# A change to a kernel

A Trainium2 kernel in Tile. Each change is traced through the code before it is run; then its result is given, and at the end why.

## The inputs

From the reference program:

~~~python
D_MODEL = 1024
BATCH = 1
SEQ = 256
DEPTH = 1
N_ATTN_HEADS = 8
HEAD_DIM = 64
D_ATTN = N_ATTN_HEADS * HEAD_DIM
MOBA_BLOCK = 256
MOBA_TOPK = 3
Q_CHUNK = 16
N_BUCKETS = 32
MAX_EXACT = N_BUCKETS // 2
MAX_DISTANCE = 128
D_LRU = D_MODEL // 2
N_LRU_BLOCKS = 8
LRU_BLOCK = D_LRU // N_LRU_BLOCKS
LRU_CONV_W = 4
LRU_C = 8.0
D_MIX = D_ATTN + D_LRU
D_IN_PROJ = 3 * D_ATTN + 2 * D_LRU
D_FF = 2816
FFN_CONV_W = 3
RMS_EPS = 1e-6
DEPTH_2 = 2
GRID_W = 64
NA_HEADS = 16
NA_HEAD_DIM = D_MODEL // NA_HEADS
NA_WIN_H = 8
NA_WIN_W = 16
MLA_HEADS = 16
MLA_Q_LORA = D_MODEL // 4
MLA_KV_LORA = D_MODEL // 8
MLA_NOPE = 64
MLA_ROPE = 32
MLA_V = 64
ROPE_THETA = 10000.0
Q_BLOCK = 128
FFN_DIM = 2816
N_EXPERTS = 8
TOP_K = 2
EXPERT_DIM = 1792
NORM_EPS = 1e-6
_drawn_inputs = setup_inputs
def setup_inputs(seed=0):
    out = dict(first_inputs(seed))
    for name, value in second_inputs(seed + 1).items():
        if name != "x":
            out[name + "_2"] = value
    return out
def setup_inputs(seed=0):
    import zlib
    import numpy as np
    out = dict(_drawn_inputs(seed))
    spreads = {}
    factors = {'b_r': 8.0,
     'b_i': 8.0,
     'b_conv_ffn': 3.061,
     'b_ada_2': 3.505,
     'na_rpb_2': 8.0,
     'mla_q_norm_2': 8.0,
     'mla_w_uq_2': 3.033,
     'mla_kv_norm_2': 8.0,
     'final_norm_2': 5.568}
    for name, (base, spread) in spreads.items():
        noise = np.random.default_rng([zlib.crc32(name.encode()), seed]).standard_normal(out[name].shape)
        drawn = base * np.exp(spread * noise) if base else spread * noise
        out[name] = __import__('jax').numpy.asarray(drawn.astype(out[name].dtype))
    for name, factor in factors.items():
        out[name] = (out[name] * factor).astype(out[name].dtype)
    return out
~~~

## The kernel

This version passes the check below. Parts that the changes do not touch are left out, as marked.

~~~python
import math
from contextlib import ExitStack, contextmanager
import numpy as np
import concourse.bass as bass
import concourse.tile as tile
from concourse import mybir
from concourse._compat import with_exitstack
F32 = mybir.dt.float32
F32R = mybir.dt.float32r
I32 = mybir.dt.int32
U32 = mybir.dt.uint32
AF = mybir.ActivationFunctionType
OP = mybir.AluOpType
AX = mybir.AxisListType
PSUM = bass.MemoryType.PSUM
DRAM = bass.MemoryType.DRAM
S, D = 256, 1024
KD = D // 128
# ... lines 19 to 23 left out
class Stream:
    def __init__(self, tc, hp, lp, bufs, pool, slots):
        self.tc, self.nc, self.hp, self.lp, self.bufs = tc, tc.nc, hp, lp, bufs
# ... lines 27 to 34 left out
        self.first = 0
        self.fences, self.fenced = (), 0
    def behind(self, *fences):
        self.fences, self.fenced = fences, 12
# ... lines 39 to 41 left out
        self.chunks.append(dict(tag=self.tag, dmas=dmas, tile=None, left=0))
        return len(self.chunks) - 1
    def add(self, items):
# ... lines 45 to 110 left out
    def next(self, hold=0):
        while True:
            self.ahead(hold)
            if self.pos >= self.done:
                self.prep()
            it = self.items[self.pos]
            self.pos += 1
            if it[0] == "f":
                it[2](it[3])
            self.popped += it[4]
            if it[0] == "w":
                return it[3]
    def flush(self):
        while self.pos < len(self.items) and self.items[self.pos][0] != "w":
            if self.pos >= self.done:
                self.prep()
            it = self.items[self.pos]
            self.pos += 1
            if it[0] == "f":
                it[2](it[3])
            self.popped += it[4]
# ... lines 132 to 141 left out
def consts():
# ... lines 143 to 148 left out
    row, col = (t // 64).astype(np.float32), (t % 64).astype(np.float32)
# ... lines 150 to 153 left out
def model(ctx: ExitStack, tc: tile.TileContext, A, out, cap=128):
    nc = tc.nc
    V, SC, PE, GP, SP = nc.vector, nc.scalar, nc.tensor, nc.gpsimd, nc.sync
    pool = lambda name, bufs=1, **k: ctx.enter_context(tc.tile_pool(name=name, bufs=bufs, **k))
    cst = pool("cst")
    bcp = pool("bcp", 3)
    accp = pool("accp", 1)
    sh = pool("sh", 2)
    wk = pool("wk", 2)
    sm = pool("sm", 4)
    r1 = pool("r1", 4)
# ... lines 165 to 170 left out
    def pa():
        return psA.tile([128, 512], F32, name="pa")
# ... lines 173 to 177 left out
    def pbc():
        flip[0] ^= 1
        return pb() if flip[0] else pc()
# ... lines 181 to 185 left out
    def bcast(src):
        t = bcp.tile([128, D], F32, name="bc")
        SC.dma_start(t, rows(src, D))
        return t
    W = Stream(tc, hp, lp, 6, r1, 4)
    def kview(w):
        return w.rearrange("(k p) n -> p k n", p=128)
    def plan_cols(w, c0, n):
        res = []
        for b in range(0, n, 256):
            v = kview(w)[:, :, c0 + b:c0 + b + 256]
            c = W.chunk(lambda t, v=v: [(t.rearrange("p (k n) -> p k n", k=8), v)])
# ... lines 198 to 200 left out
    def plan_two(w, c0, c1):
        a, b = plan_cols(w, c0, 256), plan_cols(w, c1, 256)
        return [a[0], b[0], a[1], b[1]]
    def plan_rows(w, n, c0=0, nk=2, per=1):
        v = kview(w)[:, :, c0:c0 + n]
        res = []
        for k0 in range(0, v.shape[1], nk):
            c = W.chunk(lambda t, k0=k0: [(t[:, :nk * n].rearrange("p (k n) -> p k n", k=nk), v[:, k0:k0 + nk])])
# ... lines 209 to 222 stand in the diff
        index = i
        res = []
        def step(k, raw):
            if k == 0:
                ada_acc[0] = (late_pool[-1] if is_late else accp).tile([128, D], F32, name="acc")
                V.tensor_scalar(ada_acc[0], raw, cact[:, 0:1], None, OP.mult)
            else:
                V.scalar_tensor_tensor(ada_acc[0], raw, cact[:, k:k + 1], ada_acc[0], op0=OP.mult, op1=OP.add)
        for c0 in range(0, KD, 2):
            c = W.chunk(lambda t, c0=c0: [(t.rearrange("p (k n) -> p k n", k=2), src[:, c0:c0 + 2])])
            for k in range(2):
                res.append(("a", c, lambda t, k=k: t[:, k * D:(k + 1) * D], lambda raw, kk=c0 + k: step(kk, raw)))
# ... lines 235 to 253 stand in the diff
                V.tensor_copy(mo_col[layer, index], col)
            if (layer, index) in ((0, 0), (0, 3), (1, 0)):
                ada_shift[layer, index] = pair(sh, [KD, 128], "shift")
                split_to(*ada_shift[layer, index], ps[0:KD, 0:128])
                return
            row = sm.tile([KD, 128], F32, name="row")
            V.tensor_copy(row, ps[0:KD, 0:128])
            SP.dma_start(dr_ada[layer * 6 + index].rearrange("(k n) -> k n", k=KD), row)
        res.append(("f", before, after))
        return res
    def plan_ffn(w_up, w_down, c_a, c_b):
        ups, dns = [], plan_rows(w_down, D)
# ... lines 266 to 268 left out
        for j in range(24):
            seq += ups[2 * j:2 * j + 2]
            if j >= 2:
                seq.append(dns[j - 2])
# ... lines 273 to 295 left out
    def phase(tag, make, adas=()):
        W.tag = tag
        ws = make()
# ... lines 299 to 315 left out
    def plan_mla():
# ... lines 317 to 321 left out
        for g0 in (0, 2):
            c = W.chunk(lambda t, g0=g0: [(t[:, :1536].rearrange("p (k n) -> p k n", k=2),
# ... lines 324 to 326 left out
        return (down + [("w", c_kv, lambda t: kv3(t, 64)), ("w", c_kv, lambda t: kv3(t, 0), lambda: wnope[0])]
                + uq + plan_rows(A["mla_w_o_2"][0], D))
    phase("mla", plan_mla)
    plan_moe(W)
    epsc = cst.tile([128, 1], F32, name="epsc")
    GP.memset(epsc, EPS)
    xres = cst.tile([128, 2, D], F32, name="xres")
    xin = A["x"][0].rearrange("(t p) d -> p t d", p=128)
    for t in range(2):
        SP.dma_start(xres[:, t], xin[:, t])
    def bcast(src):
        t = bcp.tile([128, D], F32, name="bc")
        SP.dma_start(t, rows(src, D))
        return t
    def ada(layer, i):
        return bcast(dr_ada[layer * 6 + i])
    SC.activation(sm.tile([128, 1], F32, name="warm"), epsc, AF.Sqrt)
    g_pre_mix = bcast(A["g_pre_mix"])
    W.load()
    jp = cst.tile([128, 128], I32, name="jp")
    GP.iota(jp, pattern=[[1, 128]], base=0, channel_multiplier=-1)
    ident = cst.tile([128, 128], F32, name="ident")
# ... lines 349 to 354 stand in the diff
    GP.memset(vrow, 0.0)
    fl = lambda ap, n: bass.AP(tensor=ap.tensor, offset=ap.offset, ap=[[128, n], [1, 128]])
    r = 0
    for name, n in (("w_conv_lru", 16), ("b_conv_lru", 4), ("b_r", 4), ("b_i", 4), ("lam", 4), ("c_2", 8)):
        GP.dma_start(vrow[r:r + n, 0], fl(A[name], n))
        r += n
    wcf = A["w_conv_ffn"]
    GP.dma_start(vrow[0:88, 1], fl(wcf, 88))
    GP.dma_start(vrow[0:44, 2], bass.AP(tensor=wcf.tensor, offset=wcf.offset + 88 * 128, ap=[[128, 44], [1, 128]]))
    GP.dma_start(vrow[0:96, 3], fl(A["b_ada_2"], 96))
    GP.dma_start(vrow[44:88, 2], fl(A["b_conv_ffn"], 44))
    vcol = cst.tile([128, 4, 96], F32, name="vcol")
    def small_vectors():
        for i, n in ((0, 40), (1, 88), (2, 88), (3, 96)):
            ps = pc()
            PE.transpose(ps[:, 0:n], vrow[0:n, i], ident[0:n, 0:n])
            V.tensor_copy(vcol[:, i, 0:n], ps[:, 0:n])
        SC.activation(cact, vcol[:, 0, 32:40], AF.Silu)
    cact = cst.tile([128, KD], F32, name="cact")
    @contextmanager
    def in_order(*engines):
        cur = nc.cur_bb
        last = cur.bb.instructions[-1]
        yield
        traced = cur.bb.instructions
        start = next(k for k in reversed(range(len(traced))) if traced[k] is last) + 1
        prev = {}
        for i in traced[start:]:
            if i.engine in [e.engine for e in engines]:
                if i.engine in prev:
                    tc.add_manual_dep(i, prev[i.engine], mybir.DependencyInfo(
                        mybir.DependencyClass.NoSync, mybir.DependencyReason.DATA), reason="in_order")
                prev[i.engine] = i.name
    def proj(ps, hT):
        hi, lo = (w.rearrange("p (k n) -> p k n", k=8) for w in W.next())
        for n, (w, x) in enumerate(((hi, hT[0]), (lo, hT[0]), (hi, hT[1]))):
            for k in range(KD):
                PE.matmul(ps, lhsT=w[:, k], rhs=x[:, k], start=n + k == 0, stop=n == 2 and k == KD - 1)
    def tokmm(acc, xT, k, w, first, last, ts=(0, 1), halves=2, n=512, o=0):
        for t in ts:
            xh, xl = (x[:, k, t * 128:(t + 1) * 128] for x in xT)
            ws = [[y[:, o + j * n:o + (j + 1) * n] for y in w] for j in range(halves)]
            for j in range(halves):
                PE.matmul(acc[t][j][:, :n], lhsT=xh, rhs=ws[j][0], start=first, stop=False)
                PE.matmul(acc[t][j][:, :n], lhsT=xh, rhs=ws[j][1], start=False, stop=False)
            for j in range(halves):
                PE.matmul(acc[t][j][:, :n], lhsT=xl, rhs=ws[j][0], start=False, stop=last)
    def warm(f=AF.Sqrt):
# ... lines 403 to 408 stand in the diff
        e = epsc
        if more is not None:
# ... lines 411 to 417 stand in the diff
            V.tensor_scalar(q, ss, -0.5 / n, -0.5 * EPS, OP.mult, OP.add)
# ... lines 419 to 425 stand in the diff
        return ss
    def split_to(hi, lo, src, scale=None):
        if scale is None:
            return SC.copy(hi, src), V.tensor_sub(lo, src, hi.bitcast(F32))
        else:
            SC.activation(hi, src, AF.Copy, scale=scale)
            V.scalar_tensor_tensor(lo, src, scale, hi.bitcast(F32), op0=OP.mult, op1=OP.subtract)
    def pair(p, shape, name):
        return (p.tile(shape, F32R, name=name + "h"), p.tile(shape, F32R, name=name + "l"))
    ssx = {}
    def square(t, j, again=False):
        if "junk" not in ssx:
            ssx["junk"] = cst.tile([128, 512], F32, name="junk")
        if j == 0 and not again:
            ssx[t] = sm.tile([128, 2], F32, name="ssx")
        SC.activation(ssx["junk"], xres[:, t, j * 512:(j + 1) * 512], AF.Square, accum_out=ssx[t][:, j:j + 1])
    def norm_r(t):
        return rsqrt(ssx[t][:, 1:2], D, ssx[t][:, 0:1])
    def norm_rows(t, scale, shift=None, r=None):
        r = norm_r(t) if r is None else r
        h = wk.tile([128, D], F32, name="h")
        for j in range(2):
            sl = slice(j * 512, (j + 1) * 512)
            V.scalar_tensor_tensor(h[:, sl], xres[:, t, sl], r, scale[:, sl], op0=OP.mult, op1=OP.mult)
# ... lines 450 to 455 stand in the diff
            for b in range(2):
                ps = pbc().rearrange("p (j n) -> p j n", j=4)
                if shift is not None:
                    for i, x in enumerate(shift):
                        PE.matmul(ps, lhsT=x, rhs=identr[:, b * 4:b * 4 + 4, None].to_broadcast([KD, 4, 128]),
                                  start=i == 0, stop=False)
                for j in range(4):
                    k = b * 4 + j
                    if shift is None:
                        PE.transpose(ps[:, j], h[:, k * 128:(k + 1) * 128], ident)
                    else:
                        PE.matmul(ps[:, j], lhsT=h[:, k * 128:(k + 1) * 128], rhs=ident, start=False, stop=j == 3,
                                  is_transpose=True)
                hi, lo = (x[:, b * 4:b * 4 + 4, t * 128:(t + 1) * 128] for x in hT)
                fs = SC.copy(hi, ps)
# ... lines 471 to 496 stand in the diff
            for j in range(2):
                sl = slice(j * 512, (j + 1) * 512)
                V.tensor_mul(tmp[:, sl], acc[t][j], g[:, sl])
                V.tensor_add(xres[:, t, sl], xres[:, t, sl], tmp[:, sl])
                square(t, j)
        return f
    def accs():
        return [[pa(), pa()], [pa(), pa()]]
    def out_proj(oT, resid, more=0):
        acc = accs()
        ws = []
        warm()
        for k in range(KD):
            w = W.next(hold=len(ws) + (more if k >= KD - 3 else 0))
            if k < KD - 3:
# ... lines 512 to 520 stand in the diff
        mx = sm.tile([128, 2], F32, name="mx")[:, :n]
        sums = sm.tile([128, 2], F32, name="sums")[:, :n]
        for i in range(n):
            if biases is not None:
                V.tensor_tensor_reduce(Ps[i], srcs[i], biases[i], scale=1.0, scalar=-3.0e38, op0=OP.add, op1=OP.max,
                                       accum_out=mx[:, i:i + 1])
            else:
                V.tensor_reduce(mx[:, i:i + 1], srcs[i], axis=AX.X, op=OP.max)
        V.tensor_scalar(mx, mx, -scale, None, OP.mult)
        for i in range(n):
            SC.activation(Ps[i], srcs[i] if biases is None else Ps[i], AF.Exp, bias=mx[:, i:i + 1], scale=scale,
                          accum_out=sums[:, i:i + 1])
        V.reciprocal(sums, sums)
        for i in range(n):
            V.tensor_scalar(Ps[i], Ps[i], sums[:, i:i + 1], None, OP.mult)
    def back(x, n):
        return x.rearrange("p (m n) -> p m n", n=n)[:, :, ::-1]
    def turn_P(P, pt, causal, rev):
        for h in range(2):
            ps = pbc()
            p3 = ps.rearrange("p (k t n) -> p k t n", k=2, t=2)
            for kt in range(2):
                for t in range(2):
                    if not (causal and kt > t):
                        PE.transpose(p3[:, kt, t], P[:, t, h, kt * 128:(kt + 1) * 128], ident)
# ... lines 546 to 552 left out
        ps = pbc()
# ... lines 554 to 559 left out
    def attention(n, prepare, scores, softmax, v, oT, p, causal=False, rev=0, between={}, lead=1):
# ... lines 561 to 576 left out
        PE.matmul(ps, lhsT=qh, rhs=kh, start=True, stop=False)
        PE.matmul(ps, lhsT=qh, rhs=kl, start=False, stop=False)
        PE.matmul(ps, lhsT=ql, rhs=kh, start=False, stop=True)
    def qk_proj(p, hT, kpads, rev, qs=None):
        def f(i):
            ps = pbc()
            proj(ps[:, :256], hT)
            q = pair(p, [128, 256], "q") if qs is None else qs[i % len(qs)]
            if rev:
                split_to(*(x.rearrange("p (m n) -> p m n", n=rev) for x in q), back(ps[:, :256], rev), scale=0.125)
            else:
                split_to(*q, ps[:, :256], scale=0.125)
            ps = pbc()
            proj(ps[:, :256], hT)
            kp = kpads[i % len(kpads)]
            for h in range(2):
                sl = slice(h * 64, h * 64 + 64)
                split_to(kp[0][sl, h], kp[1][sl, h], ps[sl, :256])
            return q, kp
# ... lines 596 to 606 left out
    def fill_na(neg):
        SP.dma_start(bass.AP(tensor=dr_na.tensor, offset=dr_na.offset, ap=[[3584, 128], [448, 8], [1, 448]]),
                     neg[:, None, :].to_broadcast([128, 8, 448]))
        rpb = A["na_rpb_2"]
        for d in range(7):
            SP.dma_start(bass.AP(tensor=dr_na.tensor, offset=dr_na.offset + 8 * 7168 + d * 64,
                                 ap=[[7169, 49], [448, 16], [1, 16]]),
                         bass.AP(tensor=rpb.tensor, offset=rpb.offset + (d + 4) * 31 + 7, ap=[[0, 49], [465, 16], [1, 16]]))
        for c in [*range(8), *range(57, 64)]:
            st = min(max(c - 8, 0), 48)
            SP.dma_start(bass.AP(tensor=dr_na.tensor, offset=dr_na.offset + c * 7168 + st, ap=[[448, 16], [64, 7], [1, 16]]),
                         bass.AP(tensor=rpb.tensor, offset=rpb.offset + 4 * 31 + st - c + 15, ap=[[465, 16], [31, 7], [1, 16]]))
    def ffn(hT, p, act, resid, mid=None):
        acc = accs()
        f = {}
        last = []
        for j in range(24):
            if j == 20 and mid:
                mid()
            if j < 22:
                ps = [pbc(), pbc()]
                for u in range(2):
                    proj(ps[u][:, :256], hT)
                f[j] = pair(p, [128, 256], "f")
                act(j, ps[0][:, :256], ps[1][:, :256], f[j])
                if j == 21:
                    warm()
            if j >= 2:
                w = W.next(hold=len(last))
                fj = [x.rearrange("p (o n) -> p o n", o=1) for x in f.pop(j - 2)]
                if j < 22:
# ... lines 638 to 651 stand in the diff
        xc, rg, ig, gel, av = (p.tile([128, 4, S], F32, name=x) for x in ("xc", "rg", "ig", "gel", "av"))
        with ExitStack() as ph2:
            q = ph2.enter_context(tc.tile_pool(name="lru0", bufs=1))
            bd = q.tile([128, 4, 2, 128], F32, name="bd")
            GP.memset(bd, 0.0)
            for g, name in enumerate(("w_r", "w_i")):
                wv = A[name][0].rearrange("(i u) c d -> u c i d", u=2)
                for u in range(2):
                    GP.dma_start(bd[u * 64:u * 64 + 64, :, g, u * 64:u * 64 + 64], wv[u])
# ... lines 661 to 663 left out
            GP.memset(t5, 0.0)
            GP.memset(rb, 0.0)
            GP.dma_start(t5[0:32], A["c_t5"])
            GP.dma_start(rb[0:32], A["rel_bias"])
            GP.dma_start(cm, A["c_causal"])
            for t in range(2):
                for j in range(2):
                    square(t, j)
            norm_T(hT, g_pre_mix)
            for i in range(4):
                ps = pb()
                proj(ps[:, :256], hT)
# ... lines 676 to 741 left out
        both = []
        between = {0: lru_gain, 1: lambda: [lru_scan(i) for i in (0, 1)], 2: lambda: [lru_scan(i) for i in (2, 3)],
                   3: lru_out}
        with ExitStack() as ph2:
# ... lines 746 to 748 left out
            def load_T(i):
                if i < 4:
                    Ts[i] = q.tile([128, 2, 256], F32, name="T")
                    SP.dma_start(Ts[i], bass.AP(tensor=dr_t5.tensor, offset=dr_t5.offset + 2 * i * 384,
# ... lines 753 to 755 left out
            k3 = wk.tile([128, 2, 2, 256], F32R, name="h")
            kpads.append((k3[:, 0], k3[:, 1]))
            for x in kpads[2]:
                for h in range(2):
                    GP.memset(x[64 - h * 64:128 - h * 64, h].bitcast(F32), 0.0)
            q3 = wk.tile([128, 4, 256], F32R, name="h")
            qs = [pair(q, [128, 256], "q") for _ in range(2)] + [(q3[:, 0], q3[:, 1])]
            def scores(i, qk):
                (qh, ql), (kh, kl) = qk
                p0, p1 = pa(), pa()
# ... lines 766 to 770 left out
            def softmax(i, sc, P):
                load_T(i + 1)
                softmax_rows([P[:, 0, h, 0:128] for h in range(2)], [sc[0][:, h * 128:(h + 1) * 128] for h in range(2)],
                             [Ts[i][:, h, 128:256] for h in range(2)], 1.0)
                softmax_rows([P[:, 1, h] for h in range(2)], [sc[1][:, h * 256:(h + 1) * 256] for h in range(2)],
                             [Ts[i][:, h] for h in range(2)], 1.0)
            attention(4, qk_proj(q, hT, kpads, 128, qs), scores, softmax, v, mT, q, causal=True, rev=128,
# ... lines 778 to 784 stand in the diff
        p3 = ph.enter_context(tc.tile_pool(name="ffn1f", bufs=3))
        r2 = ph.enter_context(tc.tile_pool(name="r2a", bufs=3))
        W.ring("ffn1", r2, 3)
        late_pool.append(ph.enter_context(tc.tile_pool(name="late1", bufs=2)))
        g_post_ffn = bcast(A["g_post_ffn"])
        neg = p.tile([128, 448], F32, name="neg")
# ... lines 791 to 797 stand in the diff
                y = p3.tile([128, S], F32, name=f"y{o}")
                c = o + j
                SC.activation(y, ps, AF.Identity, scale=vcol[:, 2, c:c + 1], bias=vcol[:, 2, 44 + c:45 + c])
                for s in range(1, 3):
                    w = vcol[:, 1, (2 - s) * 44 + c:(2 - s) * 44 + c + 1]
                    V.scalar_tensor_tensor(y[:, s:], ps[:, :S - s], w, y[:, s:], op0=OP.mult, op1=OP.add)
                ys.append(y)
            SC.activation(ys[1], ys[1], AF.Gelu_apprx_tanh)
# ... lines 806 to 815 stand in the diff
        q = ph.enter_context(tc.tile_pool(name="na2", bufs=2))
        hT = pair(p, [128, KD, S], "hT")
        oT = pair(p, [128, KD, S], "oT")
        v = p.tile([128, 2, D], F32, name="v")
        kpads = make_kpads(p, 3)
        qs = [(p.tile([128, 256], F32R, name=f"qh{i}"), p.tile([128, 256], F32R, name=f"ql{i}")) for i in range(3)]
        Ts = {}
        def load_T(i):
            if i >= 8:
                return
            T = q.tile([128, 2, 6, 64], F32, name="T")
            for rp in range(2):
                SP.dma_start(T[rp * 64:rp * 64 + 64].rearrange("p h m k -> p h (m k)"),
                             bass.AP(tensor=dr_na.tensor, offset=dr_na.offset + 2 * i * 448 + (1 - rp) * 64,
# ... lines 830 to 841 stand in the diff
        def scores(i, qk):
            (qh, ql), (kh, kl) = qk
            res = []
            for t in range(2):
                ps = pa()
                for h in range(2):
                    scores3(ps[:, h * 256:(h + 1) * 256], qh[:, t * 128:(t + 1) * 128], ql[:, t * 128:(t + 1) * 128],
                            kh[:, h], kl[:, h])
                res.append(ps)
            return res
        def softmax(i, sc, P):
            load_T(i + 1)
            for t in range(2):
                softmax_rows([P[:, t, h] for h in range(2)], [sc[t][:, h * 256:(h + 1) * 256] for h in range(2)],
                             [Ts[i][:, h, 2 - 2 * t:6 - 2 * t].rearrange("p m k -> p (m k)") for h in range(2)], 1.0)
# ... lines 857 to 872 stand in the diff
            y = p3.tile([128, S], F32, name="y")
# ... lines 874 to 884 stand in the diff
    oT = (po.tile([128, KD, S], F32R, name="oh"), po.tile([128, KD, S], F32R, name="ol"))
    with ExitStack() as ph:
        p = ph.enter_context(tc.tile_pool(name="mla", bufs=1))
        cT = pair(p, [128, 3, S], "cT")
        wnope.append(pair(p, [128, 1024], "wn"))
        v = p.tile([128, 2, D], F32, name="v")
        qn = p.tile([128, 384], F32, name="qn")
# ... lines 892 to 896 left out
        def turn(x, n, t, tmp):
            x1, x2 = x[:, :, 0::2], x[:, :, 1::2]
            cs, sn = (rope[:, t, u][:, None, :].to_broadcast([128, n, 16]) for u in range(2))
            V.tensor_mul(tmp[:, 0], x1, cs)
            V.tensor_mul(tmp[:, 1], x2, sn)
            V.tensor_mul(tmp[:, 2], x1, sn)
            V.tensor_mul(tmp[:, 3], x2, cs)
            V.tensor_sub(x1, tmp[:, 0], tmp[:, 1])
            V.tensor_add(x2, tmp[:, 2], tmp[:, 3])
# ... lines 906 to 921 stand in the diff
                            tokmm(acc, hT, 2 * c + kk, ws[c], c + kk == 0, 2 * c + kk == 7, ts=ts, halves=1, n=n,
                                  o=kk * 416 + c0)
                for t in range(2):
                    sl = slice(t * 128, (t + 1) * 128)
                    r = rsqrt(sumsq(ssx["junk"][:, c0:c1], acc[t][0][:, 0:c1 - c0]), c1 - c0)
                    V.scalar_tensor_tensor(dn[t][:, c0:c1], acc[t][0][:, 0:c1 - c0], r, qn[:, c0:c1],
                                           op0=OP.mult, op1=OP.mult)
                    ps = pc()
                    if c0 == 0:
                        for j in range(2):
                            PE.transpose(ps[:, j * 128:(j + 1) * 128], dn[t][:, j * 128:(j + 1) * 128], ident)
                        split_to(cT[0][:, 0:2, sl], cT[1][:, 0:2, sl], ps[:, :256].rearrange("p (j n) -> p j n", j=2))
                        continue
                    PE.transpose(ps[:, 0:128], dn[t][:, 256:384], ident)
                    split_to(cT[0][:, 2, sl], cT[1][:, 2, sl], ps[:, 0:128])
                    V.tensor_copy(dn[t][:, 384:416], acc[t][0][:, 128:160])
                    tmp = sm.tile([128, 4, 1, 16], F32, name="rt1")
                    turn(dn[t][:, 384:416].rearrange("p (o n) -> p o n", o=1), 1, t, tmp)
                    PE.transpose(ps[0:32, 128:256], dn[t][:, 384:416], ident)
                    for h in range(2):
                        split_to(kT[0][0][64:96, h, sl], kT[0][1][64:96, h, sl], ps[0:32, 128:256])
            k3 = wk.tile([128, 2, 2, S], F32R, name="h")
            kT.append([k3[:, 0], k3[:, 1]])
            q3 = wk.tile([128, 2, 2, S], F32R, name="h")
            for x in range(2):
                GP.tensor_copy(kT[1][x][64:96], kT[0][x][64:96].bitcast(F32))
# ... lines 948 to 950 left out
        acc = accs()
# ... lines 952 to 960 left out
        ps = pc()
# ... lines 962 to 968 left out
        def prepare(i):
            if i % 2 == 0:
# ... lines 971 to 975 left out
                for t in range(2):
                    SC.copy(qt[0][:, t].rearrange("p h n -> p (h n)"), acc[t][0][:, :384])
                    tmp = q.tile([128, 4, 4, 16], F32, name="rt4")
# ... lines 979 to 1007 left out
        attention(8, prepare, scores, softmax, v, oT, q, lead=2)
# ... lines 1009 to 1014 left out
    xrt = accp.tile([128, D], F32, name="acc").rearrange("p (b j n) -> p b j n", b=2, j=4)
    lgT = [sh.tile([KD, 128], F32, name="shift" + x) for x in "hl"]
# ... lines 1017 to 1029 left out
    out_proj(oT, gated(g_a1), more=2)
    W.flush()
    with moe_ph as ph:
# ... lines 1033 to 1045 left out
        V.tensor_scalar(tri, jp, 0.0, None, op0=OP.is_gt)
        io8 = p.tile([128, 8], F32, name="io8")
        GP.iota(io8, pattern=[[1, 8]], base=0, channel_multiplier=0, allow_small_or_imprecise_dtypes=True)
# ... lines 1049 to 1070 left out
        ps = pc()
# ... lines 1072 to 1076 left out
        for t in range(2):
            h = norm_rows(t, *mo_rows, r=rs[t])
            for j in range(2):
                sl = slice(j * 512, (j + 1) * 512)
                fs = SC.copy(hr[0][:, t, sl], h[:, sl])
                fv = (GP if (t, j) in ((0, 0), (0, 1), (1, 1)) else V).tensor_sub(hr[1][:, t, sl], h[:, sl], hr[0][:, t, sl].bitcast(F32))
# ... lines 1083 to 1087 left out
        V.tensor_reduce(sums, pr, axis=AX.X, op=OP.add)
# ... lines 1089 to 1092 left out
        V.tensor_reduce(sums, w, axis=AX.X, op=OP.add)
# ... lines 1094 to 1097 left out
        ps = pc()
# ... lines 1099 to 1104 left out
        q3 = ph.enter_context(tc.tile_pool(name="moe3", bufs=3))
# ... lines 1106 to 1111 left out
        V.tensor_reduce(wj, tmp4, axis=AX.X, op=OP.add)
        V.tensor_mul(tmp4, oh, b4(posm))
        V.tensor_reduce(pj, tmp4, axis=AX.X, op=OP.add)
# ... lines 1115 to 1117 left out
        V.scalar_tensor_tensor(pj, tf, 128.0, pj, op0=OP.mult, op1=OP.add)
# ... lines 1119 to 1125 left out
        def collect(g):
# ... lines 1127 to 1132 left out
            def first(t):
                SC.activation(rows[t][:, 0], rows[t][:, 0], AF.Copy, scale=wj[:, t, 0:1])
            def half(t, j):
# ... lines 1136 to 1141 left out
        def experts(st, slots, gate=None, yacc=None):
            ex = {}
            def gather(e0):
# ... lines 1145 to 1160 left out
                def back_map(u):
                    ps = pc()
                    p3 = ps[:, :288].rearrange("p (t n) -> p t n", t=2)
# ... lines 1164 to 1166 left out
                    ws = q3.tile([128, 1], F32, name="ws")
# ... lines 1168 to 1180 left out
            def down(g, hold=0, late=None):
# ... lines 1182 to 1184 left out
                ws = []
# ... lines 1186 to 1194 left out
                for j in range(2 if late is not None else 0):
                    for b, w in enumerate(ws):
                        tokmm([[E["y"][0][j]]], [x[:, b:b + 1] for x in g["hT"]], 0, w, False, b == g["n"] - 1, ts=(0,),
                              halves=1, o=j * 512)
# ... lines 1199 to 1232 left out
            def run():
                steps = gather(0)
# ... lines 1235 to 1237 left out
                for e in range(8):
                    E = ex[e]
                    b0 = 0
                    for j in range(4):
# ... lines 1242 to 1273 left out
                        if j == 0 and e % 2 == 1 and e < 7:
                            steps = ahead
                        if gate is not None and e == 7 and j == 0:
                            g = ex[7]["last"] = gate()
                            both = collect(g)
                            when = {(2, 0): both[0][0], (2, 1): both[1][0], (2, 5): both[0][1], (3, 2): both[0][2]}
                fs, fv = turn_h(prev)
# ... lines 1281 to 1331 left out
~~~

## The check

Each version is built for the chip and then run in the instruction-level simulator with its race detector on. The run must end, and the outputs must be finite and agree with the reference within bounds. A version can fail by a data race, a semaphore race, a deadlock, NaN or inf, wrong values, a read of memory that it has not written, or a refusal by the build. The simulator fills memory that was never written with NaN and refuses most reads of bytes that still belong to an earlier tile. Tile gives a tile its slot at its first write; tiles of one tag take their slots in the order in which the code first writes them, while other ready work may be reordered; a deadlock over slots is found when the kernel is built.

## Change 1, to the kernel above

~~~diff
--- before.py
+++ after.py
@@ -209,14 +209,11 @@
             res += [("w", c, lambda t, k=k: t[:, k * n:(k + per) * n]) for k in range(0, nk, per)]
         return res
     ada_acc, ada_shift = {}, {}
-    LATE = ((0, 2), (1, 5), (1, 2), (1, 3), (1, 4))
+    LATE = ((0, 3), (0, 2), (1, 5), (1, 2))
+    TURNED = ((0, 0), (0, 1), (0, 5), (1, 0), (1, 1), (1, 3), (1, 4))
     dr_ada = dr.tile([12, D], F32, name="dr_ada")
     late_pool, late = [], []
     mo_col = {(1, i): cst.tile([128, KD], F32, name=f"mc{i}") for i in (3, 4)}
-    def run_late():
-        while late:
-            fn, acc = late.pop(0)
-            fn(acc)
     def plan_ada(layer, i):
         src = kview(A["w_ada_2"][layer])[:, :, i * D:(i + 1) * D]
         plus1 = i in (1, 4)
@@ -235,19 +232,39 @@
         is_late = (layer, i) in LATE
         def before():
             if is_late:
-                late.append((finish, ada_acc[0]))
+                late.append((sum_rows, store_rows, ada_acc[0]))
             return ada_acc[0]
         def after(acc):
             if not is_late:
                 finish(acc)
+        def sum_rows(acc, ps):
+            o = (layer * 6 + index) * KD
+            for k in range(KD):
+                PE.matmul(ps, lhsT=pick[:, 7 - k:15 - k], rhs=acc[:, k * 128:(k + 1) * 128], start=k == 0, stop=False)
+            PE.matmul(ps, lhsT=ident[0:96, o:o + KD], rhs=vrow[0:96, 3], start=False, stop=True)
+        def store_rows(ps):
+            if (layer, index) in ((0, 0), (0, 3), (1, 0)):
+                ada_shift[layer, index] = pair(sh, [KD, 128], "shift")
+                split_to(*ada_shift[layer, index], ps)
+                return
+            row = sm.tile([KD, 128], F32, name="row")
+            V.tensor_scalar(row, ps, float(plus1), None, OP.add)
+            SP.dma_start(dr_ada[layer * 6 + index].rearrange("(k n) -> k n", k=KD), row)
         def finish(acc):
-            ps = pbc()
-            for k in range(KD):
-                PE.matmul(ps[:, k:k + 1], lhsT=acc[:, k * 128:(k + 1) * 128], rhs=ones.bitcast(F32)[:, 0:1],
-                          start=True, stop=True)
+            if (layer, index) not in TURNED:
+                ps = pbc()[0:KD, 0:128]
+                sum_rows(acc, ps)
+                store_rows(ps)
+                return
             col = sm.tile([128, KD], F32, name="adac")
+            for b in range(2):
+                ps = pbc()
+                for j in range(4):
+                    k = b * 4 + j
+                    PE.transpose(ps[:, j * 128:(j + 1) * 128], acc[:, k * 128:(k + 1) * 128], ident)
+                V.tensor_reduce(col[:, b * 4:b * 4 + 4], ps.rearrange("p (j n) -> p j n", j=4), axis=AX.X, op=OP.add)
             b = vcol[:, 3, (layer * 6 + index) * KD:(layer * 6 + index + 1) * KD]
-            V.scalar_tensor_tensor(col, ps[:, 0:KD], float(plus1), b, op0=OP.add, op1=OP.add)
+            V.scalar_tensor_tensor(col, col, float(plus1), b, op0=OP.add, op1=OP.add)
             ps = pbc()
             PE.transpose(ps[0:KD, 0:128], col, ident)
             if (layer, index) in mo_col:
@@ -349,6 +366,9 @@
     V.tensor_scalar(ident, jp, 0.0, None, op0=OP.is_equal)
     ones = cst.tile([128, 128], F32R, name="ones")
     V.tensor_scalar(ones, ident, 0.0, 1.0, op0=OP.mult, op1=OP.add)
+    pick = cst.tile([128, 15], F32, name="pick")
+    GP.memset(pick, 0.0)
+    GP.memset(pick[:, 7:8], 1.0)
     identr = cst.tile([KD, KD], F32R, name="identr")
     V.tensor_scalar(identr, jp[0:KD, 0:KD], 0.0, None, op0=OP.is_equal)
     vrow = cst.tile([128, 4, 128], F32, name="vrow")
@@ -403,6 +423,11 @@
         d = sm.tile([128, 1], F32, name="warm")
         tc.keep_in_program_order(SC.activation(d, epsc, f))
     def rsqrt(ss, n, more=None):
+        steps = rsqrt_steps(ss, n, more)
+        for _ in range(2):
+            next(steps)
+        return next(steps)
+    def rsqrt_steps(ss, n, more=None):
         y = sm.tile([128, 1], F32, name="ry")
         q = sm.tile([128, 1], F32, name="rq")
         u = sm.tile([128, 1], F32, name="ru")
@@ -411,7 +436,9 @@
             e = sm.tile([128, 1], F32, name="re")
             V.tensor_scalar(e, more, 1.0 / n, EPS, OP.mult, OP.add)
             V.tensor_scalar(u, e, -0.5, None, OP.mult)
+        yield
         SC.activation(y, ss, AF.Sqrt, scale=1.0 / n, bias=e)
+        yield
         if more is not None:
             V.scalar_tensor_tensor(q, ss, -0.5 / n, u, op0=OP.mult, op1=OP.add)
         else:
@@ -419,7 +446,7 @@
         V.reciprocal(y, y)
         V.scalar_tensor_tensor(u, y, q, y, op0=OP.mult, op1=OP.mult)
         V.scalar_tensor_tensor(y, u, 1.5, y, op0=OP.add, op1=OP.mult)
-        return y
+        yield y
     def sumsq(junk, src):
         ss = sm.tile([128, 1], F32, name="ss")
         SC.activation(junk, src, AF.Square, accum_out=ss)
@@ -450,6 +477,12 @@
             if shift is not None:
                 (GP if (t, j) in ((0, 0), (0, 1)) else V).tensor_add(h[:, sl], h[:, sl], shift[:, sl])
         return h
+    def keep_clock(n):
+        if n:
+            ps = pbc()
+            for _ in range(n):
+                tc.keep_in_program_order(PE.matmul(ps, lhsT=ones, rhs=ones[:, None, :].to_broadcast([128, 4, 128]),
+                                                   start=True, stop=True))
     def norm_T(hT, scale, shift=None):
         for t in range(2):
             h = norm_rows(t, scale)
@@ -471,26 +504,143 @@
                 fv = V.tensor_sub(lo, ps, hi.bitcast(F32))
                 if t == 0 and b == 0:
                     W.behind(fs, fv)
-    def post_norm(g):
-        def f(acc, t):
-            junk = wk.tile([128, D], F32, name="h")
-            tmp = wk.tile([128, D], F32, name="h")
-            ss = {}
-            for j in range(2):
-                sl, so = (slice(i * 512, (i + 1) * 512) for i in (j, 1 - j))
-                ss[j] = sm.tile([128, 1], F32, name="ss")
-                f = SC.activation(junk[:, sl], acc[t][j], AF.Square, accum_out=ss[j])
-                if t == 1 and j == 0:
-                    with tc.issue_after(f.ins):
-                        square(0, 1)
-                V.tensor_mul(tmp[:, so], acc[t][1 - j], g[:, so])
-            r = rsqrt(ss[1], D, ss[0])
-            for j in range(2):
-                sl = slice(j * 512, (j + 1) * 512)
-                V.scalar_tensor_tensor(xres[:, t, sl], tmp[:, sl], r, xres[:, t, sl], op0=OP.mult, op1=OP.add)
-                if t == 1 or j == 0:
-                    square(t, j)
-        return f
+    def crossing(products, acc, g, scale, post):
+        half = [slice(j * 512, (j + 1) * 512) for j in range(2)]
+        tmp, h, ra, rx, ss = {}, {}, {}, {}, {}
+        def times_g(t, j):
+            if t not in tmp:
+                tmp[t] = wk.tile([128, D], F32, name="h")
+            V.tensor_mul(tmp[t][:, half[j]], acc[t][j], g[:, half[j]])
+        def square_acc(t, j):
+            ss[t, j] = sm.tile([128, 1], F32, name="ss")
+            SC.activation(ssx["junk"], acc[t][j], AF.Square, accum_out=ss[t, j])
+        def add_x(t, j):
+            x = xres[:, t, half[j]]
+            if post:
+                V.scalar_tensor_tensor(x, tmp[t][:, half[j]], ra[t], x, op0=OP.mult, op1=OP.add)
+            else:
+                V.tensor_add(x, x, tmp[t][:, half[j]])
+        def acc_r(t):
+            return rsqrt_steps(ss[t, 1], D, ss[t, 0])
+        def x_r(t):
+            return rsqrt_steps(ssx[t][:, 1:2], D, ssx[t][:, 0:1])
+        def rows_of(t, j):
+            if t not in h:
+                h[t] = wk.tile([128, D], F32, name="h")
+            V.scalar_tensor_tensor(h[t][:, half[j]], xres[:, t, half[j]], rx[t], scale[:, half[j]],
+                                   op0=OP.mult, op1=OP.mult)
+        with in_order(PE, SC, V):
+            products(0)
+            products(1)
+            stores = []
+            def sum_late():
+                if late:
+                    bank = pa()
+                for i, (sum_rows, store_rows, row) in enumerate(late):
+                    ps = bank[0:KD, i * 128:(i + 1) * 128]
+                    sum_rows(row, ps)
+                    stores.append(lambda f=store_rows, ps=ps: f(ps))
+                late.clear()
+            if post:
+                square_acc(0, 0)
+                times_g(0, 1)
+                square_acc(0, 1)
+                times_g(0, 0)
+                sum_late()
+                r = acc_r(0)
+                next(r), next(r)
+                ra[0] = next(r)
+                add_x(0, 0)
+                square_acc(1, 0)
+                add_x(0, 1)
+                square(0, 0)
+                times_g(1, 1)
+                square(0, 1)
+                times_g(1, 0)
+                rx0, r1 = x_r(0), None
+                next(rx0), next(rx0)
+                square_acc(1, 1)
+                r1 = acc_r(1)
+                next(r1), next(r1)
+                rx[0] = next(rx0)
+                rows_of(0, 0)
+            else:
+                for j in range(2):
+                    times_g(0, j)
+                    add_x(0, j)
+                    square(0, j)
+                sum_late()
+                rx0 = x_r(0)
+                next(rx0), next(rx0)
+                times_g(1, 0)
+                add_x(1, 0)
+                square(1, 0)
+                rx[0] = next(rx0)
+                rows_of(0, 0)
+            hT, shift, between, fill = yield
+            banks = {}
+            def shifts(t):
+                for b in range(2):
+                    banks[t, b] = ps = pbc().rearrange("p (j n) -> p j n", j=4)
+                    if shift is not None:
+                        for i, x in enumerate(shift):
+                            PE.matmul(ps, lhsT=x, rhs=identr[:, b * 4:b * 4 + 4, None].to_broadcast([KD, 4, 128]),
+                                      start=i == 0, stop=False)
+            def turn(t, b):
+                ps = banks[t, b]
+                for j in range(4):
+                    k = b * 4 + j
+                    if shift is None:
+                        PE.transpose(ps[:, j], h[t][:, k * 128:(k + 1) * 128], ident)
+                    else:
+                        PE.matmul(ps[:, j], lhsT=h[t][:, k * 128:(k + 1) * 128], rhs=ident, start=False, stop=j == 3,
+                                  is_transpose=True)
+            to = lambda t, b: [x[:, b * 4:b * 4 + 4, t * 128:(t + 1) * 128] for x in hT]
+            head = lambda t, b: SC.copy(to(t, b)[0], banks[t, b])
+            rest = lambda t, b: V.tensor_sub(to(t, b)[1], banks[t, b], to(t, b)[0].bitcast(F32))
+            shifts(0)
+            turn(0, 0)
+            head(0, 0)
+            if post:
+                rows_of(0, 1)
+                turn(0, 1)
+                head(0, 1)
+                ra[1] = next(r1)
+                for j in range(2):
+                    add_x(1, j)
+                    square(1, j)
+                rest(0, 0)
+                rx1 = x_r(1)
+                next(rx1), next(rx1)
+                rest(0, 1)
+            else:
+                times_g(1, 1)
+                add_x(1, 1)
+                square(1, 1)
+                rows_of(0, 1)
+                turn(0, 1)
+                rest(0, 0)
+                rx1 = x_r(1)
+                next(rx1), next(rx1)
+                head(0, 1)
+            for store in stores:
+                store()
+            shifts(1)
+            if between:
+                between()
+            keep_clock(fill)
+            rx[1] = next(rx1)
+            rows_of(1, 0)
+            rows_of(1, 1)
+            for b in range(2):
+                turn(1, b)
+                fs = head(1, b)
+            if not post:
+                rest(0, 1)
+            for b in range(2):
+                fv = rest(1, b)
+            W.behind(fs, fv)
+        yield
     def gated(g):
         def f(acc, t):
             tmp = wk.tile([128, D], F32, name="h")
@@ -512,9 +662,14 @@
                 tokmm(acc, oT, k, w, k == 0, False)
             else:
                 ws.append((k, w))
-        for t in range(2):
+        def products(t):
             for k, w in ws:
                 tokmm(acc, oT, k, w, False, k == KD - 1, ts=(t,))
+        if not more:
+            W.flush()
+            return resid(products, acc)
+        for t in range(2):
+            products(t)
             resid(acc, t)
     def softmax_rows(Ps, srcs, biases, scale):
         n = len(Ps)
@@ -638,14 +793,16 @@
                     tokmm(acc, fj, 0, w, j == 2, False)
                 else:
                     last.append((fj, w, j == 23))
-        for t in range(2):
+        def products(t):
             for fj, w, e in last:
                 tokmm(acc, fj, 0, w, False, e, ts=(t,))
-            resid(acc, t)
+        W.flush()
+        return resid(products, acc)
     dr_t5 = dr.tile([8, 384], F32, name="dr_t5")
     dr_na = dr.tile([64, 16, 7, 64], F32, name="dr_na")
     with ExitStack() as ph:
         p = ph.enter_context(tc.tile_pool(name="mix", bufs=1))
+        late_pool.append(accp)
         hT = pair(p, [128, KD, S], "hT")
         mT = pair(p, [128, 4, S], "mT")
         v = p.tile([128, 2, 512], F32, name="v")
@@ -778,7 +935,8 @@
                       between=between, lead=2)
         g_post_mix = bcast(A["g_post_mix"])
         g_pre_ffn = bcast(A["g_pre_ffn"])
-        out_proj(both, post_norm(g_post_mix))
+        cross = out_proj(both, lambda f, acc: crossing(f, acc, g_post_mix, g_pre_ffn, True))
+        next(cross)
     W.flush()
     with ExitStack() as ph:
         p = ph.enter_context(tc.tile_pool(name="ffn1", bufs=1))
@@ -791,7 +949,7 @@
         GP.memset(neg, NEG)
         fill_na(neg)
         hT = pair(p, [128, KD, S], "hT")
-        norm_T(hT, g_pre_ffn)
+        cross.send((hT, None, None, 12))
         def conv_act(j, pu, pg, dst):
             ys = []
             for o, ps in ((0, pu), (22, pg)):
@@ -806,10 +964,9 @@
             V.tensor_mul(ys[0], ys[0], ys[1])
             split_to(dst[0], dst[1], ys[0])
         na_row = []
-        ffn(hT, p3, conv_act, post_norm(g_post_ffn), lambda: na_row.append(ada(0, 1)))
-        na_row = na_row[0]
-        W.flush()
-        run_late()
+        cross = ffn(hT, p3, conv_act, lambda f, acc: crossing(f, acc, g_post_ffn, na_row[0], True),
+                    lambda: na_row.append(ada(0, 1)))
+        next(cross)
     W.flush()
     with ExitStack() as ph:
         p = ph.enter_context(tc.tile_pool(name="na", bufs=1))
@@ -830,12 +987,17 @@
                                      ap=[[7168, 64], [448, 2], [1, 384]]))
             Ts[i] = T
         load_T(0)
+        acc, ws = [], []
+        def first_products():
+            acc.extend(accs())
+            for k in range(3):
+                ws.append(W.next(hold=W.bufs))
+                tokmm(acc, hT, k, ws[k], k == 0, False, ts=(0,))
+        cross.send((hT, ada_shift[0, 0], first_products, 0))
         g_a0 = ada(0, 2)
-        norm_T(hT, na_row, ada_shift[0, 0])
-        acc = accs()
         for k in range(KD):
-            w = W.next()
-            tokmm(acc, hT, k, w, k == 0, k == KD - 1)
+            w = ws[k] if k < 3 else W.next()
+            tokmm(acc, hT, k, w, k == 0, k == KD - 1, ts=(1,) if k < 3 else (0, 1))
         for t in range(2):
             for j in range(2):
                 (SC.copy if j else V.tensor_copy)(v[:, t, j * 512:(j + 1) * 512], acc[t][j])
@@ -857,16 +1019,17 @@
         attention(8, qk_proj(q, hT, kpads, 0, qs), scores, softmax, v, oT, q, lead=2)
         W.flush()
         ff_row = ada(0, 4)
-        out_proj(oT, gated(g_a0))
+        cross = out_proj(oT, lambda f, acc: crossing(f, acc, g_a0, ff_row, False))
+        next(cross)
     W.flush()
     with ExitStack() as ph:
         p = ph.enter_context(tc.tile_pool(name="ffn2", bufs=1))
         p3 = ph.enter_context(tc.tile_pool(name="ffn2f", bufs=3))
         r2 = ph.enter_context(tc.tile_pool(name="r2b", bufs=3))
         W.ring("ffn2", r2, 3)
-        late_pool.append(ph.enter_context(tc.tile_pool(name="late2", bufs=3)))
+        late_pool.append(ph.enter_context(tc.tile_pool(name="late2", bufs=1)))
         hT = pair(p, [128, KD, S], "hT")
-        norm_T(hT, ff_row, ada_shift[0, 3])
+        cross.send((hT, ada_shift[0, 3], None, 0))
         g_f0 = []
         ml_row = []
         def glu(j, pg, pu, dst):
@@ -874,11 +1037,9 @@
             SC.activation(y, pg, AF.Silu)
             V.tensor_mul(y, y, pu)
             split_to(dst[0], dst[1], y)
-        ffn(hT, p3, glu, lambda acc, t: gated(g_f0[0])(acc, t),
-            lambda: (g_f0.append(ada(0, 5)), ml_row.append(ada(1, 1))))
-        ml_row = ml_row[0]
-        W.flush()
-        run_late()
+        cross = ffn(hT, p3, glu, lambda f, acc: crossing(f, acc, g_f0[0], ml_row[0], False),
+                    lambda: (g_f0.append(ada(0, 5)), ml_row.append(ada(1, 1))))
+        next(cross)
     W.flush()
     moe_ph = ctx.enter_context(ExitStack())
     po = moe_ph.enter_context(tc.tile_pool(name="oh", bufs=1))
@@ -906,16 +1067,22 @@
         with ExitStack() as ph2:
             p0 = ph2.enter_context(tc.tile_pool(name="mla0", bufs=1))
             hT = pair(p0, [128, KD, S], "hT")
-            norm_T(hT, ml_row, ada_shift[1, 0])
-            g_a1 = ada(1, 2)
             wr0 = accp.tile([128, D], F32, name="acc")[:, :128].rearrange("p (u k e) -> p u k e", u=2, k=KD)
             SP.dma_start(wr0[:, 0], kview(A["moe_w_router_2"][0]))
-            ws = []
+            ws, kv = [], []
+            def first_products():
+                kv.extend([[pa()], [pa()]])
+                for c in range(3):
+                    ws.append(W.next(hold=W.bufs))
+                    for kk in range(2):
+                        tokmm(kv, hT, 2 * c + kk, ws[c], c + kk == 0, False, ts=(0,), halves=1, n=160, o=kk * 416 + 256)
+            cross.send((hT, ada_shift[1, 0], first_products, 0))
+            g_a1 = ada(1, 2)
             dn = [wk.tile([128, D], F32, name="h") for t in range(2)]
             for c0, c1, n in ((256, 384, 160), (0, 256, 256)):
-                acc = [[pa()], [pa()]]
-                for ts in ((0, 1), (0,), (1,)):
-                    for c in range(3) if len(ts) == 2 else (3,):
+                acc = [[pa()], [pa()]] if c0 == 0 else kv
+                for ts, cs in (((0, 1) if c0 == 0 else (1,), range(3)), ((0,), (3,)), ((1,), (3,))):
+                    for c in cs:
                         if c == len(ws):
                             ws.append(W.next(hold=c))
                         for kk in range(2):
~~~

### Trace

1. Hunks in order.
   - `LATE` gains (0,3) and loses (1,3), (1,4). `TURNED` is new and `run_late` goes.
   - `plan_ada`: late entries become (sum_rows, store_rows, row). Sums use `pick` (fp32 [128,15]), with the bias from `ident[0:96, o:o+KD]` times `vrow[0:96, 3]`. `finish` has a turned branch.
   - `pick` is built in `cst`.
   - `rsqrt` is split into the generator `rsqrt_steps`.
   - `keep_clock` writes one `pbc()` bank.
   - `post_norm` is replaced by the generator `crossing` (wk tag "h", sm tags, pa and pbc banks, `ssx`, `xres`, `hT`).
   - `out_proj` and `ffn` return that generator.
   - mix appends `accp` to `late_pool`.
   - ffn1, na, ffn2 and mla send `hT`, shift, a `between` function and a fill. `late2` goes from 3 buffers to 1.
   - The na and mla projections start part of token tile 0 inside the crossing.

2. `pick` and the sums. `pick[:, 7 - k:15 - k]` has its 1.0 column at local index k, so for k=0 row 0 and for k=7 row 7 receives the partition sum of `acc[:, k*128:...]`. The bias offset runs to o=88 and 88:96 fits in 96. `GP.memset(pick, 0.0)` and the memset of column 7 write it before use. `float(plus1)` is added in `store_rows`. Closed.

3. Do two sums in one pa bank destroy each other? The second group's `start=k == 0` clears bits over the bank's quadrant, but the Trainium skill's PSUM page says it clears bits and not data. Group 0 ends with `stop=True` before group 1 begins, so nothing accumulates on it afterwards. Closed.

4. A pa slot for `bank`. How many slots psA has is left out. With four, all are taken by `accs()`. Before `sum_late()` the post path has issued `square_acc(0, 0)`, `times_g(0, 1)`, `square_acc(0, 1)` and `times_g(0, 0)`, so both acc[0] banks are past their last reads. The other path has issued `times_g(0, j)` for both j. A slot can be freed by earlier instructions.

5. `rsqrt_steps`: the first next stops after `e` and `u`, the second after the Sqrt, the third yields `y`. `rsqrt` takes two and returns the third. Four chains per crossing fit the four sm buffers of "ry", "rq", "ru" and "re", and four "ss" tiles fit too.

6. wk tag "h", two buffers, post path: tmp[0], tmp[1], h[0], h[1]. h[0] is first written by `rows_of(0, 0)` after `add_x(0, 1)`, the last read of tmp[0]. h[1] is first written after `add_x(1, j)`. On the other path `rows_of(0, 0)` follows `add_x(0, 1)`, and `rows_of(1, 0)` follows `add_x(1, 1)`. No wait runs backwards against `in_order`.

7. Banks of `pbc()`: banks[0,0] and [1,0] share one pool, [0,1] and [1,1] the other. With fill 12 and no shift, `keep_clock` writes its bank between [0,0] and [1,0]. `rest(0, 0)` is earlier there, so two slots suffice. Its output AP is [128,512] against an rhs of [128,4,128]. The element counts match; whether the builder wants equal ranks is not shown.

8. Late rows. The `adas` of each phase are left out, so which phase runs (0,3) is not visible; the `accp` append suggests mix. The rows of (0,2) and (1,2) are stored in `for store in stores: store()`, and `g_a0 = ada(0, 2)` and `g_a1 = ada(1, 2)` now follow `cross.send`, so the DRAM reads come after the writes.

9. bc tiles, three buffers: na_row takes g_post_mix's slot, g_a0 takes g_pre_ffn's, ff_row takes g_post_ffn's, g_f0 na_row's, ml_row g_a0's, g_a1 ff_row's. Each predecessor has had its last read by then.

10. The na crossing, post=True (it comes from ffn1). `first_products` runs at `between()` and does `tokmm(acc, hT, k, ...)` for k=0,1,2 with ts=(0,). It reads `x[:, k, 0:128]` of both hi and lo. Writers: `head(0, 0)` and `rest(0, 0)` cover k 0 to 3, and both precede `between()`. Even k 4 to 7 would be ready, since post has `rest(0, 1)` before `for store in stores`. The later loop does ts=(1,) for k<3 with `k == 0` as start. Closed.

11. The mla crossing. The generator comes from ffn2 as `crossing(f, acc, g_f0[0], ml_row[0], False)`, so post=False. Its `first_products` is
    `for c in range(3): ... for kk in range(2): tokmm(kv, hT, 2 * c + kk, ..., ts=(0,), halves=1, n=160, ...)`.
    The contraction index is 0,1 for c=0, then 2,3 for c=1, then 4,5 for c=2. Is `hT` for token tile 0 complete through index 5 at that point?

12. Second half with post=False, in issue order: `shifts(0)`, `turn(0, 0)`, `head(0, 0)`; in the else branch `times_g(1, 1)`, `add_x(1, 1)`, `square(1, 1)`, `rows_of(0, 1)`, `turn(0, 1)`, `rest(0, 0)`, the two nexts of `rx1`, `head(0, 1)`; then the stores, `shifts(1)`, `between()`, `keep_clock(0)`, `rows_of(1, ...)`, `turn(1, b)` with `head(1, b)`, and only then
    `if not post: rest(0, 1)`.
    `to(t, b)` selects `x[:, b * 4:b * 4 + 4, t * 128:...]`, so `rest(0, 1)` is the only writer of the lo part at indices 4 to 7, tokens 0 to 127.

13. What does c=2 read? `tokmm` takes `xh, xl = (x[:, k, t * 128:(t + 1) * 128] for x in xT)` and issues `PE.matmul(acc[t][j][:, :n], lhsT=xl, rhs=ws[j][0], ...)`. For k=4, xh was written by `head(0, 1)`. xl is `hT[1][:, 4, 0:128]`, traced before its writer. Index 5 is the same.

14. Could the dependency tracker repair this? It follows the order in which code issues accesses. The matmul is traced first and `rest(0, 1)` second, which makes a write-after-read edge: the write waits for the matmul. `in_order(PE, SC, V)` adds edges only within an engine in traced order and cannot move the read later.

15. Could the bytes hold something legitimate? `hT = pair(p0, [128, KD, S], "hT")` is a fresh tile in `mla0`, opened just before. Its lo half gets its slot at `rest(0, 0)`, which writes only indices 0 to 3. Indices 4 and 5 hold either never-written bytes or bytes of an earlier phase's tile. The access is ordered against other instructions, so it is no race; it is a read of unwritten or stale memory, on every schedule.

16. The other post=False crossing (na to ffn2) sends `None` as `between`, so its late `rest(0, 1)` still precedes every product of ffn2. The mix to ffn1 crossing has no `between` either. The fault is confined to mla.

17. Remaining mla code: kv[1] is started with ts=(1,) for c 0 to 2, then c=3 for each tile, with stop at 2c+kk=7. The c0=0 pass uses ts=(0,1) over all four chunks after the crossing. These are consistent. How `W.next(hold=W.bufs)` loads is left out.

18. Weighing. The open items are psA's slots, the phase of (0,3), the rank in `keep_clock` and how `W.next(hold=W.bufs)` loads; none shows a fault in the printed lines. The read of `hT[1][:, 4:6, 0:128]` before `rest(0, 1)` is certain and would be met at the start of the mla phase. The simulator should refuse that read or meet its NaN fill there. Since earlier phases used the SBUF under `mla0`, refusal as another tile's or unwritten bytes is the forecast.

Verdict before the run: it reads memory that it has not written, or goes out of bounds (chance of passing: 3 in 100).

### Result

The version read memory that it had not written, or went out of bounds.

~~~text
RuntimeError: Attempt to read data for sbuf tensor hTl_7355 (id: 997) accessed memory that's potentially conflicting with
  - T_4742 (line 983, id: 638)
~~~

## Trying a fix

Steps 11 to 14 found this: `hTl_7355` is the lo half of mla's `hT`, read by `first_products` at indices 4 and 5 before `rest(0, 1)`. `T_4742` (line 983, id 638) is the stale bytes' owner. Tile 0 must be complete before `between()`.

~~~diff
--- before.py
+++ after.py
@@ -624,4 +624,5 @@
                 next(rx1), next(rx1)
                 head(0, 1)
+                rest(0, 1)
             for store in stores:
                 store()
@@ -636,6 +637,4 @@
                 turn(1, b)
                 fs = head(1, b)
-            if not post:
-                rest(0, 1)
             for b in range(2):
                 fv = rest(1, b)
~~~

With `rest(0, 1)` right after `head(0, 1)`, both halves of token tile 0 are written before `between()` on either path. The new Vector order only needs `turn(0, 1)` and `head(0, 1)`, both earlier, and `banks[0, 1]` is released sooner, so no backward wait appears. The bytes are the same. What remains is risk in mla and MoE code that the first run never reached, and in left-out phase lists. Chance of passing: 85 in 100.

The patched version passed the check.

The pass confirms that with `rest(0, 1)` ahead of `between()` the early mla products read written bytes; the patched version was not run on a chip. The patch cures the fault and keeps the early products. It gives up the late place of `rest(0, 1)` on Vector in both crossings with `post` false, though the one into ffn2 has no `between` and did not need it. Just before `between()` would also do.

## Why change 1 failed

A read is tied only to the writes traced before it, so every writer of the chunks and tokens that a product reads must be issued first. Before the change `norm_T` wrote all of `hT` ahead of the first product. A chip would be harmed: `in_order(PE, SC, V)` keeps each engine's order and Tile makes the later write wait for the matmul, so stale bytes would enter the kv sums.

The trace in hindsight. Steps 12 to 15 decided it.

Step 5 is false in "Four chains per crossing": with `post` false only `rx0` and `rx1` exist, two chains and no "ss" tiles. Four is right with `post` true.

Step 17 is false in "ts=(0,1) over all four chunks": (0, 1) covers `range(3)`, and chunk 3 runs once for each token tile.

Step 4 ("With four") and step 8 ("suggests mix") rested on left-out lines. The build and the pass of the patched version settle that psA's slots and the operand ranks in `keep_clock` are accepted, and that the late rows give right values there. They do not show which phase runs (0,3).

To carry over. When products are moved into the middle of a split-precision hand-over, check for each contraction index that both the high and the low writer are issued earlier, separately on every branch of the hand-over.
